# A change to a kernel

A Trainium2 kernel in Tile. Each change is traced through the code before it is run; then its result is given, and at the end why.

## The inputs

From the reference program:

~~~python
D_MODEL = 1024
BATCH = 1
SEQ = 128
DEPTH = 1
DEC_BATCH = 1
DEC_SEQ = 512
PAST_LEN = 128
GRID_W = 64
N_HEADS = 16
N_KV_HEADS = 4
HEAD_DIM = 64
ATT_WIDTH = N_HEADS * HEAD_DIM
KV_WIDTH = N_KV_HEADS * HEAD_DIM
CONV_WIDTH = D_MODEL
CONV_K = 3
D_FF = 2816
Q_BLOCK = 128
ROPE_THETA = 10000.0
AXIS_DIM = HEAD_DIM // 2
N_ADA = 6
EPS = 1e-6
IN_SPLITS = (ATT_WIDTH, KV_WIDTH, KV_WIDTH, CONV_WIDTH, CONV_WIDTH, CONV_WIDTH, D_MODEL, D_MODEL)
IN_WIDTH = 3 * CONV_WIDTH + ATT_WIDTH + 2 * KV_WIDTH + 2 * D_MODEL
kernel_name = "hybrid_diffusion_prefix_gqa_shortconv_step"
_drawn_inputs = setup_inputs
def setup_inputs(seed: int = 0) -> dict:
    key = jax.random.key(seed)
    ks = jax.random.split(key, 24)
    f32 = jnp.float32
    nrm = lambda k, shape, s: (jax.random.normal(k, shape, f32) * s)
    gain = lambda k, shape: 1.0 + 0.05 * jax.random.normal(k, shape, f32)
    return {
        "x_prompt": nrm(ks[0], (BATCH, SEQ, D_MODEL), 1.0),
        "x_sample": nrm(ks[1], (DEC_BATCH, DEC_SEQ, D_MODEL), 1.0),
        "cache_k": nrm(ks[2], (DEC_BATCH, DEPTH, PAST_LEN, N_KV_HEADS, HEAD_DIM), 1.0),
        "cache_v": nrm(ks[3], (DEC_BATCH, DEPTH, PAST_LEN, N_KV_HEADS, HEAD_DIM), 1.0),
        "c": nrm(ks[4], (DEC_BATCH, D_MODEL), 1.0),
        "c_ctx": nrm(ks[5], (D_MODEL,), 1.0),
        "w_ada": nrm(ks[6], (DEPTH, D_MODEL, N_ADA * D_MODEL), 0.5 * D_MODEL ** -0.5),
        "b_ada": nrm(ks[7], (DEPTH, N_ADA * D_MODEL), 0.01),
        "g_pre1": gain(ks[8], (DEPTH, D_MODEL)),
        "g_post1": gain(ks[9], (DEPTH, D_MODEL)),
        "g_pre2": gain(ks[10], (DEPTH, D_MODEL)),
        "g_post2": gain(ks[11], (DEPTH, D_MODEL)),
        "w_in": nrm(ks[12], (DEPTH, D_MODEL, IN_WIDTH), D_MODEL ** -0.5),
        "q_norm": gain(ks[13], (DEPTH, HEAD_DIM)),
        "k_norm": gain(ks[14], (DEPTH, HEAD_DIM)),
        "w_att_out": nrm(ks[15], (DEPTH, ATT_WIDTH, D_MODEL), ATT_WIDTH ** -0.5),
        "conv_w": nrm(ks[16], (DEPTH, CONV_K, CONV_WIDTH), CONV_K ** -0.5),
        "w_conv_out": nrm(ks[17], (DEPTH, CONV_WIDTH, D_MODEL), CONV_WIDTH ** -0.5),
        "w_o": nrm(ks[18], (DEPTH, D_MODEL, D_MODEL), D_MODEL ** -0.5),
        "w_up": nrm(ks[19], (DEPTH, D_MODEL, 2 * D_FF), D_MODEL ** -0.5),
        "conv_ffn": nrm(ks[20], (DEPTH, CONV_K, 2 * D_FF), CONV_K ** -0.5),
        "w_down": nrm(ks[21], (DEPTH, D_FF, D_MODEL), D_FF ** -0.5),
    }
def setup_inputs(seed=0):
    import zlib
    import numpy as np
    out = dict(_drawn_inputs(seed))
    spreads = {}
    factors = {'cache_k': 8.0,
     'cache_v': 8.0,
     'b_ada': 3.529,
     'g_post1': 3.463,
     'g_pre2': 2.903,
     'g_post2': 3.943,
     'q_norm': 8.0}
    for name, (base, spread) in spreads.items():
        noise = np.random.default_rng([zlib.crc32(name.encode()), seed]).standard_normal(out[name].shape)
        drawn = base * np.exp(spread * noise) if base else spread * noise
        out[name] = __import__('jax').numpy.asarray(drawn.astype(out[name].dtype))
    for name, factor in factors.items():
        out[name] = (out[name] * factor).astype(out[name].dtype)
    return out
~~~

## The kernel

This version passes the check below. Parts that the changes do not touch are left out, as marked.

~~~python
import math
from contextlib import ExitStack
import numpy as np
import concourse.bass as bass
import concourse.tile as tile
from concourse import mybir
from concourse.masks import make_identity
from concourse._compat import with_exitstack
F32 = mybir.dt.float32
F32R = mybir.dt.float32r
AF = mybir.ActivationFunctionType
ALU = mybir.AluOpType
# ... lines 13 to 16 left out
NTOK = 640
# ... lines 18 to 20 left out
NKV = 4
# ... lines 22 to 24 left out
HALF = NCOL // 2
# ... lines 26 to 53 left out
def trunk_layer(ctx, tc, x_prompt, x_sample, cache_k, cache_v, c, c_ctx, w_ada, b_ada, g_pre1, g_post1, g_pre2,
# ... lines 55 to 57 left out
    V, S, G, PE = nc.vector, nc.scalar, nc.gpsimd, nc.tensor
# ... lines 59 to 67 left out
    const = ctx.enter_context(tc.tile_pool(name="const", bufs=1))
    wp = ctx.enter_context(tc.tile_pool(name="wp", bufs=3))
    ra = ctx.enter_context(tc.tile_pool(name="ra", bufs=1))
    dp = ctx.enter_context(tc.tile_pool(name="dp", bufs=1, space=bass.MemoryType.DRAM))
    early = ExitStack()
    ps = early.enter_context(tc.tile_pool(name="ps", bufs=3, space=bass.MemoryType.PSUM))
# ... lines 74 to 76 left out
    def nm(s):
        cnt[0] += 1
        return f"{s}_{cnt[0]}"
    def region(pool, tag, shape, dtype, name):
        return pool.tile([128] + shape, dtype, tag=tag, name=name)
    def ps2():
        return ps.tile([128, 1024], F32, tag="s2", name=nm("s2"), bufs=3)
    def ps1():
        return psa.tile([128, 512], F32, tag="s1", name=nm("s1"), bufs=2)
# ... lines 86 to 90 left out
    def raw_tile():
        return wp.tile([128, 1024], F32, tag="raw", name=nm("raw"), bufs=3)
    class Unit:
        def __init__(self, parts, n):
            self.parts, self.n = parts, n
        def at(self, k, c0=0, cols=None):
            a = k * self.n + c0
            return tuple(x[:, a:a + (self.n if cols is None else cols)] for x in self.parts)
    def split(raw, eng):
        n = raw.shape[1]
        hi = wp.tile([128, 1024], F32R, tag="whi", name=nm("whi"), bufs=3)
        lo = wp.tile([128, 1024], F32R, tag="wlo", name=nm("wlo"), bufs=3)
        S.activation(hi[:, :n], raw, AF.Copy)
        eng.tensor_tensor(out=lo[:, :n], in0=raw, in1=hi[:, :n].bitcast(F32), op=ALU.subtract)
        return hi, lo
    def fetch(i):
        while len(state["raw"]) < min(i, len(units), state["limit"]):
# ... lines 108 to 111 left out
            state["raw"].append(raw)
    def cut_upto(m, eng=V):
        while len(state["cut"]) < min(m, len(units), state["limit"]):
            w, k0, nk, c0, n = units[len(state["cut"])]
            raw = state["raw"][len(state["cut"])]
            state["cut"].append(Unit(split(raw[:, :nk * n], eng), n))
    def next_unit(eng=V):
        i = state["next"]
        state["next"] += 1
        fetch(i + 3)
        cut_upto(i + 2, eng)
        return state["cut"][i]
    def mm3(out, ah, al, bh, bl, start, stop):
        PE.matmul(out, ah, bh, start=start, stop=False)
        PE.matmul(out, ah, bl, start=False, stop=False)
        PE.matmul(out, al, bh, start=False, stop=stop)
    def gemm_block(out, unit, xh, xl, blk):
        b0, b1 = BLKS[blk]
        for k in range(KT):
            wh, wl = unit.at(k)
            mm3(out[:, OFF + b0:OFF + b1], wh, wl, xh[:, k, b0:b1], xl[:, k, b0:b1], k == 0, k == KT - 1)
    def gemm(xh, xl):
        unit, out = next_unit(), ps2()
        for blk in range(2):
            gemm_block(out, unit, xh, xl, blk)
        return out[:, OFF:OFF + NTOK]
    ident = const.tile([128, 128], F32, name="ident")
    make_identity(nc, ident)
    sel = const.tile([128, 32], F32, name="sel")
    V.reduce_sum(sel, ident.rearrange("p (j c) -> p c j", c=32), axis=AX.X)
    mhalf = const.tile([128, 8], F32, name="mhalf")
    G.memset(mhalf, -0.5)
    s32 = const.tile([128, 32 * KT + 30], F32, name="s32")
    G.memset(s32, 0.0)
    svec = s32[:, 0:32 * KT].rearrange("p (k c) -> p k c", c=32)
    feat = const.tile([128, 120], F32, name="feat")
    F_B, F_PRE1, F_POST1, F_PRE2, F_POST2, F_CONV = 16, 64, 72, 80, 88, 96
# ... lines 149 to 154 stand in the diff
    UL = region(ra, "r1", [KT, NTOK], F32R, "UL")
    def rstd_of(ssq, n, inv, pool):
        var = pool.tile([128, n], F32, tag=f"var{n}", name=nm("var"), bufs=NT)
        r = pool.tile([128, n], F32, tag=f"rstd{n}", name=nm("rstd"), bufs=NT)
        G.tensor_scalar(out=var, in0=ssq, scalar1=inv, scalar2=EPS, op0=ALU.mult, op1=ALU.add)
        G.tensor_tensor(out=r, in0=var, in1=mhalf[:, :n], op=ALU.pow)
        return r
    def ada_load(raw, c0):
        nc.sync.dma_start(raw.rearrange("p (k c) -> p k c", c=128), w_ada[:, c0:c0 + 128].rearrange("(k p) c -> p k c", p=128))
    def ada_mm(out, raw, row=0, start=True, stop=True):
        for k in range(KT):
            j = 32 * (k % 4)
            PE.matmul(out[j:j + 32, :], s32[:, 32 * k + 30 - row:32 * k + 62 - row], raw[:, k * 128:(k + 1) * 128], start=start and k < 4,
                      stop=stop and k >= 4, tile_position=(0, j))
    ada_raw = {}
    def ada2_load(i):
        ada_raw[i] = raw_tile()
        ada_load(ada_raw[i], (2, 4, 3, 5)[i // KT] * D + (i % KT) * 128)
    def ada2_mm(i, p=None):
        p = (ps1() if p is None else p)[:, 0:128]
        for n in range(2):
            ada_mm(p, ada_raw[2 * i + n], 2 * ((2 * i + n) % 16), n == 0, n == 1)
        return p
    def ada2_keep(i, p, acc):
        a = acc[:, i // KT * 128:i // KT * 128 + 128]
        if i % KT == 0:
            V.tensor_copy(a, p)
        else:
            V.tensor_tensor(out=a, in0=a, in1=p, op=ALU.add)
    def ada2_fold(acc):
        p = ps1()
        for i in range(2):
            PE.matmul(p[:, 32 * i:32 * i + 32], acc[:, i * 128:(i + 1) * 128], sel, start=True, stop=True)
# ... lines 188 to 195 left out
    def mod_rows(i0, n, pool, pt):
        m = n * 2 * KT
        PE.transpose(pt[0:m, 0:128], mod[:, i0:i0 + n].rearrange("p i r f -> p (i r f)"), ident)
        mrow = pool.tile([64, 128], F32, tag="mrow", name=nm("mrow"), bufs=1)
        V.tensor_copy(mrow[0:m, :], pt[0:m, 0:128])
# ... lines 201 to 205 left out
    kvp_ = atts.enter_context(tc.tile_pool(name="kv", bufs=1))
    fixed = ctx.enter_context(ExitStack())
    fixed.enter_context(tc.manual_schedule(engines={mybir.EngineType.PE, mybir.EngineType.Activation, mybir.EngineType.DVE}))
    with tc.tile_pool(name="pro", bufs=2) as pro, tc.manual_schedule(engines={mybir.EngineType.SP}):
# ... lines 210 to 212 left out
        for _ in range(WARM):
            PE.transpose(wps[:, 0:128], ident, ident)
        def load_rows(srcs, eng):
            rows = pro.tile([72, 128], F32, tag="rows", name=nm("rows"), bufs=2)
            n = 0
            for src in srcs:
                m = src.shape[0] * src.shape[1] // 128
                eng.dma_start(rows[n:n + m, :], src.rearrange("o (k p) -> (o k) p", p=128))
                n += m
            return rows[0:n, :]
# ... lines 223 to 225 left out
        def araw_tile():
            return pro.tile([128, 1024], F32, tag="araw", name=nm("araw"), bufs=4)
# ... lines 228 to 237 left out
        ada_loads(0, [araw_tile() for _ in range(2)])
        fetch(1)
        ada_loads(1, [araw_tile() for _ in range(2)])
        fetch(3)
        def features():
            ptr = ps1()
            PE.transpose(ptr[:, 0:72], rows1, ident[0:72, 0:72])
# ... lines 245 to 254 left out
        def square(t):
            junk = pro.tile([128, D], F32, tag="junk", name=nm("junk"), bufs=1)
            ssq = pro.tile([128, 1], F32, tag="ssq", name=nm("ssq"), bufs=NT)
            S.activation(junk, XT[:, t, :], AF.Square, accum_out=ssq)
            rs[t] = rstd_of(ssq, 1, 1.0 / D, pro)
        def normal(t):
            xns[t] = pro.tile([128, D], F32, tag="xn", name=nm("xn"), bufs=XB)
            V.tensor_scalar(out=xns[t], in0=XT[:, t, :], scalar1=rs[t], scalar2=None, op0=ALU.mult)
        def x_turn(t):
            p = xps[t] = ps2()
            for k in range(KT):
                PE.transpose(p[:, k * 128:(k + 1) * 128], xns[t][:, k * 128:(k + 1) * 128], ident)
        def x_copy(t, hf):
            src = xps[t].rearrange("p (k c) -> p k c", c=128)[:, 4 * hf:4 * hf + 4]
            dst = xT[:, 4 * hf:4 * hf + 4, t * 128:(t + 1) * 128]
            if t > 0 and hf == 0:
                S.activation(dst, src, AF.Copy)
            else:
                V.tensor_copy(dst, src)
        def ada1_mm(g, i):
# ... lines 275 to 278 left out
            for k in range(KT):
                j, raw, m = 32 * (k % 4), araws[g][i * n + k * n // KT], k % (KT // n) * 128 * n
                PE.matmul(out[j:j + 32, :], s32[:, 32 * k + 30:32 * k + 62], raw[:, m:m + 128 * n], start=k < 4, stop=k >= 4,
                          tile_position=(0, j))
        def ada1_copy(g):
            n = len(GROUPS[g])
            es[g] = pro.tile([128, 512], F32, tag="e", name=nm("e"))
            S.activation(es[g][:, 0:256 * n], pas[g][:, 0:256 * n], AF.Copy)
        def ada1_fold(g):
            n, pa = len(GROUPS[g]), pas[g]
            for i in range(2 * n):
                PE.matmul(pa[:, 2 * i:2 * i + 2], es[g][:, i * 128:(i + 1) * 128], sel[:, 0:2], start=True, stop=True)
# ... lines 291 to 295 left out
        def modulate(f):
            u = pro.tile([128, NTOK], F32, tag="u", name=nm("u"))
# ... lines 298 to 300 left out
            S.activation(UH[:, f, :], u, AF.Copy)
            V.tensor_tensor(out=UL[:, f, :], in0=u, in1=UH[:, f, :].bitcast(F32), op=ALU.subtract)
        def kv_mm(f, ts):
            for t in ts:
                sl = slice(t * 128, (t + 1) * 128)
                mm3(kvp[t], UH[:, f, sl], UL[:, f, sl], *state["cut"][f].at(0), f == 0, f == KT - 1)
# ... lines 307 to 310 left out
        VV = kvp_.tile([128, 6, 256], F32, name="VV")
        def k_turn(t, kd, p):
            for h in range(4):
                PE.transpose(p[:, h * 128:(h + 1) * 128], kd[:, h].rearrange("p s d -> p (s d)"), ident)
        def k_done(t, p):
# ... lines 316 to 318 left out
            S.activation(kh, p, AF.Copy)
            V.tensor_tensor(out=kl, in0=p, in1=kh.bitcast(F32), op=ALU.subtract)
# ... lines 321 to 352 left out
        kv01, kv23, kv4a = ps2(), ps2(), ps2()
# ... lines 354 to 362 left out
        for f in range(KT):
# ... lines 364 to 370 left out
            if f == 2:
                nc.sync.dma_start(VV[:, 0, :], cache_v.rearrange("t h d -> t (h d)"))
# ... lines 373 to 385 left out
            if f == 0:
                ada_loads(3, [XT[:, 4, :]] + [araw_tile() for _ in range(3)])
            kv_mm(f, (0, 1))
            if f + 1 < KT:
                g = {0: 1, 1: 2, 3: 3, 5: 4, 6: 5}.get(f)
                if g:
                    ada1_fold(g)
                modulate(f + 1)
            else:
                cut_upto(10)
            kv_mm(f, (2, 3, 4))
            if f == KT - 3:
                V.tensor_scalar(out=gains[0], in0=gains[0], scalar1=HD ** -0.5, scalar2=None, op0=ALU.mult)
                for i in range(2):
                    for a in range(2):
                        V.tensor_tensor(out=tabs[i][:, :, 0, a * 32:a * 32 + 32], in0=rt[:, :, 0, a * 32:a * 32 + 32],
                                        in1=gains[i][:, :, a * 32:a * 32 + 32].broadcast_to((128, 4, 32)), op=ALU.mult)
                        for hf in range(2):
                            d0, s0 = a * 32 + hf * 16, a * 32 + (1 - hf) * 16
                            V.tensor_tensor(out=tabs[i][:, :, 1, d0:d0 + 16], in0=rt[:, :, 1, d0:d0 + 16],
                                            in1=gains[i][:, :, s0:s0 + 16].broadcast_to((128, 4, 16)), op=ALU.mult)
            if f == KT - 2:
                cut_upto(9)
                p = ps1()
                k_turn(5, ck, p)
                k_done(5, p)
                ptr = ps1()
                PE.transpose(ptr[:, 0:48], rows2, ident[0:48, 0:48])
                V.tensor_copy(feat[:, 72:120], ptr[:, 0:48])
                V.tensor_scalar(out=feat[:, F_POST1:F_POST2 + KT], in0=feat[:, F_POST1:F_POST2 + KT], scalar1=D ** 0.5, scalar2=None,
                                op0=ALU.mult)
# ... lines 417 to 422 stand in the diff
        def rotate(pz, t, i, out, tm, eng=G):
            z = pz.rearrange("p (h d) -> p h d", d=HD)
            if t == 0:
                V.tensor_tensor(out=out, in0=z, in1=gains[i].broadcast_to((128, 4, HD)), op=ALU.mult)
                return
            z5, t5 = z.rearrange("p h (a s e) -> p h a s e", a=2, s=2), tm.rearrange("p h (a s e) -> p h a s e", a=2, s=2)
            sn = tabs[i][:, t - 1, 1, :].rearrange("p (a s e) -> p a s e", a=2, s=2)
            for hf in range(2):
                V.tensor_tensor(out=t5[:, :, :, hf, :], in0=z5[:, :, :, 1 - hf, :],
                                in1=sn[:, :, hf, :].unsqueeze(1).broadcast_to((128, 4, 2, 16)), op=ALU.mult)
            V.tensor_tensor(out=out, in0=z, in1=tabs[i][:, t - 1:t, 0, :].broadcast_to((128, 4, HD)), op=ALU.mult)
            eng.tensor_tensor(out=out, in0=out, in1=tm, op=ALU.add)
        def squares(pz):
            sq = at.tile([128, 4, HD], F32, tag="z", name=nm("sq"), bufs=ZB)
            S.activation(sq, pz.rearrange("p (h d) -> p h d", d=HD), AF.Square)
            return sq
        def factors(sq, rstd):
            ssq = at.tile([128, 4], F32, tag="ssq", name=nm("ssq"), bufs=NT)
            V.reduce_sum(ssq, sq, axis=AX.X)
            G.tensor_scalar(out=ssq, in0=ssq, scalar1=1.0 / HD, scalar2=EPS, op0=ALU.mult, op1=ALU.add)
            G.tensor_tensor(out=rstd, in0=ssq, in1=mhalf[:, :4], op=ALU.pow)
        QH, QL, rq, qfs = {}, {}, {}, {}
        def q_begin(g):
            rq[g] = at.tile([128, NT, 4], F32, tag="rq", name=nm("rq"), bufs=2)
            QH[g], QL[g] = (at.tile([128, 2, NTOK], F32R, tag=x, name=nm(x), bufs=2) for x in ("QH", "QL"))
        def q_part(pz, g, t, ks):
            sl = slice(t * 128, (t + 1) * 128)
            for k in ks:
                mm3(pz, UH[:, k, sl], UL[:, k, sl], *state["cut"][KT + 2 * g + k // 4].at(k % 4), k == 0, k == KT - 1)
        def q_rotate(pz, g, t, eng=G):
            tm = at.tile([128, 4, HD], F32, tag="z", name=nm("zt"), bufs=ZB)
            qf = qfs[g, t] = at.tile([128, 4, HD], F32, tag="qf", name=nm("qf"), bufs=2)
            rotate(pz, t, 0, qf, tm, eng)
        def q_turn(g, t, p=None):
            p = ps1() if p is None else p
            for i in range(2):
                PE.transpose(p[:, i * 128:(i + 1) * 128], qfs[g, t][:, 2 * i:2 * i + 2].rearrange("p h d -> p (h d)"), ident)
            src = p[:, 0:256].rearrange("p (i c) -> p i c", i=2)
            qh, ql = (x[g][:, :, t * 128:(t + 1) * 128] for x in (QH, QL))
            S.activation(qh, src, AF.Copy)
            def low():
                V.tensor_tensor(out=ql, in0=src, in1=qh.bitcast(F32), op=ALU.subtract)
            return low
        def q_turn_both(g):
            p = ps2()
            for t in range(2):
                for i in range(2):
                    PE.transpose(p[:, 512 * t + i * 128:512 * t + (i + 1) * 128], qfs[g, t][:, 2 * i:2 * i + 2].rearrange("p h d -> p (h d)"),
# ... lines 471 to 473 left out
            def parts():
                S.activation(qh, src, AF.Copy)
                V.tensor_tensor(out=ql, in0=src, in1=qh.bitcast(F32), op=ALU.subtract)
            return parts
        def scores(outs, g, pi, qs, kh, kl, ks):
            for n, (kk, q) in enumerate(((kh, QH[g]), (kl, QH[g]), (kh, QL[g]))):
                for h in range(2):
                    rows = slice(64 * h, 64 * h + 64)
                    PE.matmul(outs[h], q[rows, pi, qs], kk[rows, g, ks], start=n == 0, stop=n == 2, tile_position=(64 * h, 0))
# ... lines 483 to 506 left out
            ring_used(2)
            return lambda: ada2_keep(i, p, acc)
        ring_load(3)
        warm = at.tile([128, 1], F32, name="warm", bufs=1)
        S.activation(warm, mhalf[:, 0:1], AF.Exp)
        kds, kfs, rks, sqs, pzs = {}, {}, {}, {}, {}
        def k_rotate(t):
            if t in (0, 2):
                room = wide([128, 2, NKV, HD], "room")
                kf, tm = room[:, 0], room[:, 1]
                kds[t] = wide([128, NKV, 2, HD], "room")
            else:
                room = at.tile([128, 5, 256], F32, tag="PT", name=nm("room"), bufs=3)
                kf, tm = (room[:, i, :].rearrange("p (h d) -> p h d", d=HD) for i in range(2))
                kds[t] = room[:, 2:4, :].rearrange("p a (b s d) -> p (a b) s d", s=2, d=HD)
            kfs[t] = kf
            rks[t] = at.tile([128, 4], F32, tag="rk", name=nm("rk"), bufs=NT)
            rotate(kvp[t][:, 0:256], t, 1, kf, tm, V if t in (1, 3) else G)
        def k_copies(t):
            sqs[t] = squares(kvp[t][:, 0:256])
            S.activation(VV[:, 5 if t == 0 else t, :], kvp[t][:, 256:512], AF.Copy)
        def k_factors(t):
            factors(sqs.pop(t), rks[t])
        def k_double(t):
            if t == 1:
                for i in range(2):
                    G.tensor_tensor(out=kds[t][:, :, i, :], in0=kfs[t], in1=rks[t].unsqueeze(2).broadcast_to((128, NKV, HD)), op=ALU.mult)
                return
# ... lines 535 to 540 stand in the diff
            p = ps2()[:, 0:512]
            k_turn(t, kds[t], p)
            k_done(t, p)
        def q_first(t):
            pzs[t] = ps1()[:, 0:256]
            q_part(pzs[t], 0, t, range(KT))
        def q_rotate_first(t):
            q_rotate(pzs[t], 0, t, V)
            sqs["q", t] = squares(pzs[t])
        def q_factors(t):
            factors(sqs.pop(("q", t)), rq[0][:, t, :])
        PT = {}
        def small(tag, n=1, bufs=4):
            return at.tile([128, n], F32, tag=tag, name=nm(tag), bufs=bufs)
        def cut_hi(i):
            raw = state["raw"][i]
            hi, lo = (wp.tile([128, 1024], F32R, tag=x, name=nm(x), bufs=3) for x in ("whi", "wlo"))
            S.activation(hi, raw, AF.Copy)
            def low(a=0, b=1024):
                V.tensor_tensor(out=lo[:, a:b], in0=raw[:, a:b], in1=hi[:, a:b].bitcast(F32), op=ALU.subtract)
                if b == 1024:
                    ring_used(1)
            state["cut"].append(Unit((hi, lo), units[i][4]))
            return low
        class Step:
            def __init__(self, g, place=None):
                self.g, self.place = g, place
                self.ctx = place is None
                self.pr = {}
                if self.ctx:
                    p = ps2().rearrange("p (h i c) -> p h i c", h=2, c=128)
                    for i in range(2):
                        scores([p[:, h, i, :] for h in range(2)], g, i, slice(0, 128), KCH, KCL, slice(0, 128))
                    self.sc = p[:, :, 0:2, :].rearrange("p h i c -> p i h c")
                else:
                    qh, pi, qi = place
                    q0 = NCTX + qh * 256 + qi * 128
                    both = [ps2(), ps2()]
                    for b0, b1 in BLKS:
                        scores([x[:, OFF + b0:OFF + b1] for x in both], g, pi, slice(q0, q0 + 128), KH, KL, slice(b0, b1))
                    self.sc = [x[:, OFF:OFF + NTOK] for x in both]
            def most(self, h):
                if self.ctx:
                    self.mx = small("mxc", 4, 1)
                    V.tensor_reduce(out=self.mx.rearrange("p (i h) -> p i h", h=2), in_=self.sc, axis=AX.X, op=ALU.max, negate=True)
                    V.tensor_tensor(out=self.mx, in0=self.mx, in1=rq[self.g][:, 0, :], op=ALU.mult)
                    return
                qh, pi, qi = self.place
                mx = small("mx")
                V.tensor_reduce(out=mx, in_=self.sc[h], axis=AX.X, op=ALU.max, negate=True)
                rs = rq[self.g][:, 1 + 2 * qh + qi, 2 * pi + h:2 * pi + h + 1]
                V.tensor_tensor(out=mx, in0=mx, in1=rs, op=ALU.mult)
                self.pr[h] = (mx, rs)
            def exps(self, h):
                if self.ctx:
                    pr, self.sm = at.tile([128, 4, 128], F32, tag="pr", name=nm("pr"), bufs=4), small("smc", 4, 1)
                    for i in range(4):
                        S.activation(pr[:, i, :], self.sc[:, i // 2, i % 2, :], AF.Exp, bias=self.mx[:, i:i + 1],
                                     scale=rq[self.g][:, 0, i:i + 1], accum_out=self.sm[:, i:i + 1])
                    self.pr = pr
                    return
                mx, rs = self.pr[h]
                pr, sm = wide([128, NTOK]), small("sm")
                S.activation(pr, self.sc[h], AF.Exp, bias=mx, scale=rs, accum_out=sm)
                self.pr[h] = (pr, sm)
            def shares(self, h):
                if self.ctx:
                    V.reciprocal(self.sm, self.sm)
                    G.tensor_tensor(out=self.pr, in0=self.pr, in1=self.sm.unsqueeze(2).broadcast_to((128, 4, 128)), op=ALU.mult)
                    return
                pr, sm = self.pr[h]
                V.reciprocal(sm, sm)
# ... lines 613 to 618 stand in the diff
                        PE.transpose(p[:, i * 128:(i + 1) * 128], self.pr[:, i, :], ident)
                    dst = PT[self.g, "c"] = at.tile([128, 4, 128], F32, tag="PT", name=nm("PT"), bufs=3)
                    return lambda: S.activation(dst, p[:, 0:512].rearrange("p (h c) -> p h c", c=128), AF.Copy)
                qh, pi, qi = self.place
                for k in range(5):
                    PE.transpose(p[:, k * 128:(k + 1) * 128], self.pr[h][:, k * 128:(k + 1) * 128], ident)
                if qi == 0:
                    PT[self.g, qh, pi, h] = at.tile([128, 5, 256], F32, tag="PT", name=nm("PT"), bufs=3)
                dst = PT[self.g, qh, pi, h][:, :, qi * 128:(qi + 1) * 128]
                src = p[:, 0:640].rearrange("p (k c) -> p k c", c=128)
# ... lines 629 to 634 stand in the diff
                for h in range(4):
                    o = 64 * (h % 2)
                    PE.matmul(pv[o:o + 64, (h // 2) * 128:(h // 2) * 128 + 128], VV[:, 5, vcol], pt[:, h, :], start=True, stop=True,
                              tile_position=(0, o))
                dst, lo = AH[:, 2 * g:2 * g + 2, 0:128], AL[:, 2 * g:2 * g + 2, 0:128]
                src = pv[:, 0:256].rearrange("p (h c) -> p h c", c=128)
            else:
                qh, pi = divmod(pair, 2)
                pts = [PT.pop((g, qh, pi, h)) for h in range(2)]
                for k in range(5):
                    for h in (0, 1):
                        PE.matmul(pv[64 * h:64 * h + 64, 0:256], VV[:, k, vcol], pts[h][:, k, :], start=k == 0, stop=k == 4,
                                  tile_position=(0, 64 * h))
                q0 = NCTX + qh * 256
                dst, lo = AH[:, 2 * g + pi, q0:q0 + 256], AL[:, 2 * g + pi, q0:q0 + 256]
                src = pv[:, 0:256]
            return (lambda: S.activation(dst, src, AF.Copy),
                    lambda: V.tensor_tensor(out=lo, in0=src, in1=dst.bitcast(F32), op=ALU.subtract))
        def gate_part(p, c0, c1, ks):
            for k in ks:
                mm3(p, *state["cut"][16].at(k), UH[:, k, c0:c1], UL[:, k, c0:c1], k == 0, k == KT - 1)
        q_first(0)
        k_rotate(0)
        k_copies(0)
        k_rotate(2)
        k_factors(0)
        k_copies(2)
        k_rotate(4)
# ... lines 663 to 673 left out
        keep = ada_use(0, ps2())
        p = ps2()[:, 0:512]
# ... lines 676 to 694 left out
        q_part(pz, 0, 3, range(4))
        last = Step(0)
        last.most(0)
        k_into(1)
        k_into(3)
        low = q_turn(0, 2)
        low()
        q_part(pz, 0, 3, range(4, KT))
        last.exps(0)
        last.shares(0)
        def third(pz=pz):
            q_factors(2)
            q_rotate(pz, 0, 3)
            sq = squares(pz)
            after2.append(lambda: factors(sq, rq[0][:, 3, :]))
        after1, after2 = [], []
        n_ada, halves = 1, []
        q_begin(1)
        CUTS = {(0, 1): 10, (0, 2): 11, (0, 8): 12, (1, 2): 13, (1, 8): 14, (2, 2): 15, (2, 8): 16, (3, 6): 17}
        for g in range(NKV):
            if g and g + 1 < NKV:
                q_begin(g + 1)
            for i in range(0 if g else 1, 9):
                low1, low2, late_hi, end = [], [], [], []
                st = Step(g) if i == 0 else Step(g, ((i - 1) // 4, (i - 1) // 2 % 2, (i - 1) % 2))
                first = {0: (g, 2), 5: (g, 4)}.get(i)
                then = {2: (g, 3), 5: (g + 1, 0), 7: (g + 1, 1)}.get(i)
                if then and then[0] == NKV:
                    then = None
                if first:
                    low1.append(q_turn(*first))
                if i == 2:
                    hi, lo = values(g)
                    hi()
                    low1.append(lo)
                for h in range(1 if st.ctx else 2):
                    st.most(h)
                    st.exps(h)
                start, second = g == 0 and i == 1, g == 0 and i == 2
                if start:
                    low1.append(third)
                for f in low1 + ([] if second else halves):
                    f()
                if not second:
                    halves = []
                qt = None
                if g + 1 < NKV and i in (3, 5, 7):
                    qt = (g + 1, (i - 3) // 2)
                elif i == 0 or i == (2 if g else 1):
                    qt = (g, 3 if i == 0 else 4)
                blk = (i - 3) // 2 if g + 1 == NKV and i in (3, 5, 7) else None
                if i in (4, 6, 8) or (i == 1 and g):
                    hi, lo = values(*((g - 1, 3) if i == 1 else (g, (i - 4) // 2)))
                    late_hi.append(hi)
                    low2.append(lo)
                if qt:
                    pz = ps1()[:, 0:256]
                    q_part(pz, *qt, range(4))
                if blk is not None:
                    c0, c1 = 256 * blk, min(256 * blk + 256, NTOK)
                    pz = ps1()[:, 0:c1 - c0]
                    gate_part(pz, c0, c1, range(4))
                st.shares(0)
                for f in after1:
                    f()
                copy = last.turned(0)
                if last.ctx:
                    copy()
                else:
                    copy(i == 2 or (qt is None and blk is None))
# ... lines 765 to 771 left out
                if blk is not None:
                    gate_part(pz, c0, c1, range(4, KT))
                if not st.ctx:
                    st.shares(1)
                if second:
                    copy = last.turned(1)
                    low2.append(q_turn(*then))
                    copy()
                if (g, i) in CUTS:
                    low = cut_hi(CUTS[g, i])
                    if start:
                        halves = [low]
                    elif i == 2:
                        low2 += halves
                        low2.append(lambda low=low: low(0, 512))
                        halves = [lambda low=low: low(512, 1024)]
                    else:
                        end.append(low)
# ... lines 790 to 795 left out
                if not last.ctx and not second:
# ... lines 797 to 803 left out
                if qt and not start:
                    def rotation(pz=pz, qt=qt):
                        q_rotate(pz, *qt)
                        sq = squares(pz)
                        after2.append(lambda: factors(sq, rq[qt[0]][:, qt[1], :]))
                    if i == 2:
                        after1.append(rotation)
                    else:
                        rotation()
                if blk is not None:
                    S.activation(gate0[:, c0:c1], pz, AF.Copy)
# ... lines 815 to 817 left out
        gate1 = ps2()
        def gate1_part(blk, ks):
            b0, b1 = BLKS[blk]
            for k in ks:
                mm3(gate1[:, OFF + b0:OFF + b1], *state["cut"][17].at(k), UH[:, k, b0:b1], UL[:, k, b0:b1], k == 0, k == KT - 1)
# ... lines 823 to 831 left out
        hi, lo = values(NKV - 1, 3)
        hi()
        lo()
        gate1_part(1, range(4, KT))
    atts.close()
    rb = ctx.enter_context(tc.tile_pool(name="rb", bufs=1))
# ... lines 838 to 840 left out
    sm_ = ctx.enter_context(tc.tile_pool(name="sm", bufs=2))
    S.activation(MA[:, KT - 1, :], gate1[:, OFF:OFF + NTOK], AF.Sigmoid)
    single.close()
    pools = [ctx.enter_context(tc.tile_pool(name="pa", bufs=1, side="right", space=bass.MemoryType.PSUM))]
    def bank(i):
        if i >= 2 and len(pools) == 1:
            early.close()
            pools.append(ctx.enter_context(tc.tile_pool(name="pb", bufs=1, space=bass.MemoryType.PSUM)))
        return pools[i >= 2].tile([128, 512], F32, tag=f"b{i}", name=nm(f"b{i}"))
    cut, raws, pair, TT = {}, {}, {}, {}
    def hi_of(key, raw, to=None):
        n = raw.shape[1]
        if to is None:
            to = tuple(wp.tile([128, 1024], F32R, tag=x, name=nm(x), bufs=3)[:, :n] for x in ("whi", "wlo"))
        cut[key] = (raw, *to)
        S.activation(to[0], raw, AF.Copy)
    def lo_of(key):
        raw, hi, lo = cut[key]
        V.tensor_tensor(out=lo, in0=raw, in1=hi.bitcast(F32), op=ALU.subtract)
    def block(out, key, half, right, start, stop):
        _, hi, lo = cut[key]
        wh, wl = (y[:, half * 512:half * 512 + 512] for y in (hi, lo))
        th, tl = TT[right]
        for k in range(4):
            ws = slice(k * 128, (k + 1) * 128)
            for n, (p, q) in enumerate(((wh, th), (wh, tl), (wl, th))):
                PE.matmul(out, p[:, ws], q[:, k, :], start=start and k == 0 and n == 0, stop=stop and k == 3 and n == 2,
                          skip_group_check=True)
    def temp(tag):
        return sm_.tile([128, HALF], F32, tag=tag, name=nm(tag), bufs=1)
    def copied(j, tag, b, n=HALF):
        t = pair[j, tag] = temp(tag)[:, 0:n]
        S.activation(t, pair[j][b], AF.Copy)
    def added(dst, j, tag, b):
        V.tensor_tensor(out=dst, in0=pair[j][b], in1=pair.pop((j, tag)), op=ALU.add)
    def minus(out, a, b):
        V.tensor_tensor(out=out, in0=a, in1=b, op=ALU.subtract)
    def minus_both(out, a, b):
        V.scalar_tensor_tensor(out=out, in0=a, scalar=-1.0, in1=b, op0=ALU.mult, op1=ALU.subtract)
# ... lines 880 to 895 left out
    def whole(out, name):
        hi, lo = TT["m" + name]
        V.tensor_tensor(out=out, in0=hi.bitcast(F32), in1=lo.bitcast(F32), op=ALU.add)
    def right_of(name, x):
        hi, lo = TT["m" + name]
        S.activation(hi, x, AF.Copy)
        V.tensor_tensor(out=lo, in0=x, in1=hi.bitcast(F32), op=ALU.subtract)
# ... lines 903 to 906 left out
    def plain_gemm(n, hi, lo, xh, xl):
        outs = []
        for h, (b0, b1) in enumerate(BLKS):
            outs.append(bank((2 * n + h) % 8)[:, 0:HT])
            for k in range(KT):
                ws = slice(k * 128, (k + 1) * 128)
                mm3(outs[h], hi[:, ws], lo[:, ws], xh[:, k, b0:b1], xl[:, k, b0:b1], k == 0, k == KT - 1)
# ... lines 914 to 923 left out
        raw = raws[key] = raw_tile()
# ... lines 925 to 933 left out
        s1, s2, s3, s4 = (MS[:, i * 512:(i + 1) * 512] for i in range(4))
# ... lines 935 to 946 left out
    def mix(m, extra):
        d0, d1 = mrows(m)
        nxt = m + 1 if m + 1 < NP else None
        pair["m", m] = tuple(bank((3 * m + i) % 8)[:, 0:HT] for i in range(3))
        def step(x):
            b = 1 if x == "A12" else 2 if x in ("S1", "S4") else 0
            part, half = PLACE[x]
            block(pair["m", m][b], ("m", m, part), half, "m" + RIGHT[x], x in ("A11", "A12", "S1"), True)
# ... lines 955 to 999 left out
    def mix_last(m):
        S.activation(mrows(m)[1][:, 0:HT], pair["m", m][0], AF.Copy)
# ... lines 1002 to 1006 left out
    for j in range(KT):
# ... lines 1008 to 1023 left out
        outs = plain_gemm(j, *unit.parts, AH, AL)
        for out, (b0, b1) in zip(outs, BLKS):
            if j < 2:
                times(MA[:, j, b0:b1], out, MA[:, KT - 2 + j, b0:b1])
            else:
                S.activation(MA[:, j, b0:b1], out, AF.Copy)
# ... lines 1030 to 1041 left out
        S.activation(x, x, AF.Sigmoid, scale=sign)
    def b_hi(i, x):
        S.activation(BH[:, i, :], x, AF.Copy)
    def b_lo(i, x):
        minus(BL[:, i, :], x, BH[:, i, :].bitcast(F32))
    for m, (x, i) in enumerate(PAIRS):
        ex = {}
        def also(slot, f, *args):
            ex.setdefault(slot, []).append(lambda: f(*args))
        before = PAIRS[m - 1] if m else (None, None)
        e, o = 2 * before[1] if m else 0, 2 * before[1] + 1 if m else 0
        if before[0] in ("GA", "GC"):
# ... lines 1054 to 1059 left out
        elif before[0] == "X":
# ... lines 1061 to 1063 left out
            also(1, lambda: S.activation(y0, c0, AF.Copy, scale=taps_of(e)[1]))
            also(1, lambda: S.activation(y1, c1, AF.Copy, scale=taps_of(o)[1]))
# ... lines 1066 to 1084 left out
    for j in range(KT):
# ... lines 1086 to 1093 left out
        _, hi, lo = cut["v", j]
        outs = plain_gemm(j + 2, hi, lo, BH, BL)
# ... lines 1096 to 1098 left out
        V.tensor_tensor(out=sg, in0=sg, in1=MA[:, j, :], op=ALU.add)
        mh, ml = MH[j // 4][:, j % 4, :], ML[j // 4][:, j % 4, :]
        S.activation(mh, sg, AF.Copy)
# ... lines 1102 to 1105 left out
    UFS = [x[:, 0:4 * NCOL].rearrange("p (k c) -> p k c", c=NCOL) for x in r7]
# ... lines 1107 to 1121 left out
    def right_hi(name, src, a=0, b=HALF):
        S.activation(TT[name][0][:, :, a:b], QUAD[src][:, :, a:b], AF.Copy)
    def right_lo(name, src, a=0, b=HALF):
        V.tensor_tensor(out=TT[name][1][:, :, a:b], in0=QUAD[src][:, :, a:b], in1=TT[name][0][:, :, a:b].bitcast(F32), op=ALU.subtract)
    def bload(dst, which, row):
        r0 = (which * 2 + row) * KT
        nc.sync.dma_start(dst.rearrange("p (f c) -> p f c", c=128),
# ... lines 1129 to 1136 left out
    def ffn_taps(p):
        for i, a, b in cuts:
            PE.transpose(p[:, a:b], rows3[0:b - a, i, :], ident[0:b - a, 0:b - a])
        V.tensor_copy(cffn, p[:, 0:132])
        neg = cffn.rearrange("p (d o) -> p d o", d=3)[:, :, NJ:]
        V.tensor_scalar(out=neg, in0=neg, scalar1=-1.0, scalar2=None, op0=ALU.mult)
    PA, PB, ssq, roots = {}, {}, {}, {}
    def sq_a(t):
        ssq[t] = sm_.tile([128, 3], F32, tag="ssq", name=nm("ssq"), bufs=NT)
        S.activation(TX[:, 4, 0:512], PA[t], AF.Square, accum_out=ssq[t][:, 0:1])
        G.tensor_scalar(out=ssq[t][:, 0:1], in0=ssq[t][:, 0:1], scalar1=D * EPS, scalar2=None, op0=ALU.add)
    def scaled(t, i):
        cs = slice(i * 512, (i + 1) * 512)
        V.tensor_tensor(out=TX[:, 2 + t % 2, cs], in0=(PA, PB)[i][t], in1=WR[:, 1 if t == 0 else 0, cs], op=ALU.mult)
    def root(t, ssum, add):
        r = roots[t] = sm_.tile([128, 1], F32, tag="root", name=nm("root"))
        if add is None:
# ... lines 1154 to 1162 left out
        V.scalar_tensor_tensor(out=h, in0=TX[:, 2 + t % 2, :], scalar=roots[t], in1=h, op0=ALU.mult, op1=ALU.add)
# ... lines 1164 to 1168 left out
        V.tensor_scalar(out=TX[:, t % 2, :], in0=WR[:, 2 + t % 3, :], scalar1=roots[t], scalar2=None, op0=ALU.mult)
# ... lines 1170 to 1172 left out
    def turn2(t, hf):
        p = turned[t, hf] = bank((t, 5 if t == 0 else t - 1)[hf])
        for k in range(4):
            PE.transpose(p[:, k * 128:(k + 1) * 128], TX[:, t % 2, (4 * hf + k) * 128:(4 * hf + k + 1) * 128], ident)
    def modulated(t, hf):
        row = 1 if t == 0 else 0
        c0 = 1 if t == 0 else 2 + t * 128
        for k in range(4):
            f = 4 * hf + k
            dst, src = UFS[hf][:, k, c0:c0 + 128], turned[t, hf][:, k * 128:(k + 1) * 128]
            sc, sh = mod[:, 1, row, f:f + 1], mod[:, 2, row, f:f + 1]
            if k < 3 - hf:
                S.activation(dst, src, AF.Identity, scale=sc, bias=sh)
            else:
                V.tensor_scalar(out=dst, in0=src, scalar1=sc, scalar2=sh, op0=ALU.mult, op1=ALU.add)
# ... lines 1188 to 1193 left out
    def up_load(dst, o):
        nc.sync.dma_start(dst.rearrange("p (k c) -> p k c", c=128), w_up[:, o * 128:(o + 1) * 128].rearrange("(k p) c -> p k c", p=128))
# ... lines 1196 to 1214 left out
    def plain_copy(j, tok, i):
        dst = crows(j)[i][:, tok * HALF:(tok + 1) * HALF]
        S.activation(dst, plain_out[j, tok, i], AF.Copy, scale=(1.0, -1.0)[i])
# ... lines 1218 to 1231 left out
    def product(j, x):
        b = 1 if x in ("A12", "S1", "S4") else 0
        part, half = PLACE[x]
        block(pair[j][b], (j, part), half, RIGHT[x], x in ("A11", "A12", "S1"), True)
# ... lines 1236 to 1241 left out
    def tap_mid(j, i):
        y, o = acts(j)[0][i], i * NJ + j
        S.activation(y, crows(j)[i][:, 1:1 + NACT], AF.Copy, scale=cffn[:, 44 + o:45 + o])
# ... lines 1245 to 1254 left out
        V.tensor_tensor(out=ys[0], in0=ys[0], in1=ys[1], op=ALU.mult)
        if j < NJ - 4:
            nc.sync.dma_start(actd[j], ys[0])
    def act_hi(j):
        ys, parts = acts(j)
        S.activation(parts[0], ys[0], AF.Copy)
    def act_lo(j, eng=V):
        ys, parts = acts(j)
        eng.tensor_tensor(out=parts[1], in0=ys[0], in1=parts[0].bitcast(F32), op=ALU.subtract)
# ... lines 1264 to 1266 left out
            raw = dn["raw"][q] = raw_tile()
            nc.sync.dma_start(raw.rearrange("p (k c) -> p k c", c=512),
                              w_down[q * 256:(q + 1) * 256, 0:512].rearrange("(k p) c -> p k c", p=128))
    def down_hi(q):
        if "wd" not in room:
            room["wd"] = rb.tile([128, 2, 1024], F32R, tag="r7b", name="WD")
        S.activation(room["wd"][:, 0, :], dn["raw"][q], AF.Copy)
    def down_lo(q, eng=V):
        hi, lo = (room["wd"][:, i, :] for i in range(2))
        eng.tensor_tensor(out=lo, in0=dn["raw"][q], in1=hi.bitcast(F32), op=ALU.subtract)
# ... lines 1277 to 1279 left out
    def down(k, late=False):
        if dn["pms"] is None:
# ... lines 1282 to 1287 left out
        for n, (i, h) in enumerate(((0, 0), (0, 1), (1, 0))):
            for t in range(NT):
                c0 = 0 if t == 0 else 1 + t * 128
                PE.matmul(dn["pms"][t], acts(k)[1][i][:, c0:c0 + 128], w[h], start=False, stop=n == 2 and k == NJ - 1)
    def strassen(j):
        f, nxt = j - FLAG, j + 1 if j + 1 < NJ else None
        g = NJ - FLAG if nxt is None else None
        cg, cv = crows(j)
        pair[j] = tuple(bank(n)[:, 0:HALF] for n in BANKS[j])
# ... lines 1297 to 1365 left out
    def last_copy(j):
        S.activation(crows(j)[1][:, 0:HALF], pair[j][0], AF.Copy)
# ... lines 1368 to 1371 left out
        raw = raws["o", q] = raw_tile()
# ... lines 1373 to 1378 left out
    for q in range(4):
        us.append(next_unit())
# ... lines 1381 to 1401 left out
        for t in range(NT):
            if q == 0:
                PA[t] = bank(t)
            for k in (2 * q, 2 * q + 1):
                sl = slice(t * 128, (t + 1) * 128)
                mm3(PA[t], MH[k // 4][:, k % 4, sl], ML[k // 4][:, k % 4, sl], *us[q].at(k % 2), k == 0, k == KT - 1)
    KORDER = (0, 1, 2, 3, 6, 7, 4, 5)
    def wo_step(t, i):
        k = KORDER[i]
        sl = slice(t * 128, (t + 1) * 128)
        if i == 0:
            PB[t] = bank(5 + t % 3)
        mm3(PB[t], MH[k // 4][:, k % 4, sl], ML[k // 4][:, k % 4, sl], *half[k // 2].at(k % 2), i == 0, i == KT - 1)
# ... lines 1415 to 1545 left out
    def act_of(k):
        ahead = 2 if k < 6 else 5
        act_fetch(k + 3 + ahead)
        while got[1] < min(k + ahead, NJ - 4):
            c = got[1] % 8
            S.activation(AHB[:, c, :], AFB[:, c, :], AF.Copy)
            V.tensor_tensor(out=ALB[:, c, :], in0=AFB[:, c, :], in1=AHB[:, c, :].bitcast(F32), op=ALU.subtract)
            got[1] += 1
        return AHB[:, k % 8, :], ALB[:, k % 8, :]
    def finish(n, t, pm):
        row = 1 if t == 0 else 0
        cs = slice(n * 512, (n + 1) * 512)
        S.activation(JK[:, t % 2, :], pm, AF.Square, accum_out=ssqs[:, t, n:n + 1])
        V.tensor_tensor(out=EX[:, t, cs], in0=pm, in1=G2[:, row, cs], op=ALU.mult)
# ... lines 1560 to 1566 left out
        for i in range(2):
            cs = slice(i * 512, (i + 1) * 512)
# ... lines 1569 to 1572 left out
    def again(i, ts):
        k = NJ - 4 + i
        for t in ts:
            wd_step(pms[t], t, acts(k)[1], us[i // 2].at(i % 2), i == 0, False)
# ... lines 1577 to 1580 left out
    us.append(state["cut"][state["next"]])
# ... lines 1582 to 1600 left out
    pms.append(bank(BANKS[NJ - 1][0]))
# ... lines 1602 to 1611 left out
    us.append(next_unit())
# ... lines 1613 to 1624 left out
    for q in range(NU):
        us.append(next_unit())
        for k in (2 * q, 2 * q + 1):
            av[k] = act_of(k)
            if q < NU - tail:
                for t in range(NT):
                    wd_step(pms[t], t, av[k], us[2 + q].at(k % 2), False, False)
    for t in range(NT):
        for k in range(2 * (NU - tail), 2 * NU):
            wd_step(pms[t], t, av[k], us[2 + k // 2].at(k % 2), False, k == 2 * NU - 1)
# ... lines 1635 to 1639 left out
def kernel(**inputs):
# ... lines 1641 to 1650 left out
    for name, a in arrays.items():
        args.append(nc.dram_tensor(name, a.shape, _mybir.dt.from_np(a.dtype), kind="ExternalInput").ap())
    for i, (shape, dtype) in enumerate(_OUTS):
        dt = _mybir.dt.from_np(_np.dtype(dtype))
        args.append(nc.dram_tensor(f"out_{i}_dram", shape, dt, kind="ExternalOutput").ap())
# ... lines 1656 to 1659 left out
~~~

## The check

Each version is built for the chip and then run in the instruction-level simulator with its race detector on. The run must end, and the outputs must be finite and agree with the reference within bounds. A version can fail by a data race, a semaphore race, a deadlock, NaN or inf, wrong values, a read of memory that it has not written, or a refusal by the build. The simulator fills memory that was never written with NaN and refuses most reads of bytes that still belong to an earlier tile. Tile gives a tile its slot at its first write; tiles of one tag take their slots in the order in which the code first writes them, while other ready work may be reordered; a deadlock over slots is found when the kernel is built.

## Change 1, to the kernel above

~~~diff
--- before.py
+++ after.py
@@ -149,6 +149,7 @@
     scsh = const.tile([128, KT, 4], F32, name="scsh")
     mod = const.tile([128, 4, 2, KT], F32, name="mod")
     bct = dp.tile([64, 128], F32, name="bct")
+    vd = dp.tile([128, 256], F32, name="vd")
     hd = dp.tile([NT, 128, D], F32, name="hd")
     actd = dp.tile([NJ, 128, NACT], F32, name="actd")
     UH = region(ra, "r0", [KT, NTOK], F32R, "UH")
@@ -417,6 +418,7 @@
         state["next"] = KT
     AH = region(ra, "r2", [KT, NTOK], F32R, "AH")
     AL = region(ra, "r3", [KT, NTOK], F32R, "AL")
+    VR = AL[:, 6:8, :].rearrange("p k c -> p (k c)")[:, 0:1024].bitcast(F32).rearrange("p (j c) -> p j c", j=4)
     with tc.tile_pool(name="att", bufs=2) as at:
         def wide(shape, s="pr"):
             return at.tile(shape, F32, tag="pr", name=nm(s), bufs=4)
@@ -535,6 +537,9 @@
             for h in range(NKV):
                 S.activation(kds[t][:, h], kfs[t][:, h:h + 1, :].broadcast_to((128, 2, HD)), AF.Copy, scale=rks[t][:, h:h + 1])
             if t == 0:
+                nc.sync.dma_start(vd, VV[:, 5, :])
+                for i in range(4):
+                    nc.sync.dma_start(VR[32 * i:32 * i + 32], vd.rearrange("(j a) c -> a j c", a=32))
                 nc.sync.dma_start(new_v.rearrange("t h d -> t (h d)"), VV[:, 5, :])
                 nc.sync.dma_start(new_k, kds[t][:, :, 0, :])
         def k_into(t):
@@ -613,6 +618,9 @@
                 G.tensor_tensor(out=pr, in0=pr, in1=sm.broadcast_to((128, NTOK)), op=ALU.mult)
                 self.pr[h] = pr
             def turned(self, h):
+                if self.ctx and self.g < 3:
+                    dst = PT[self.g, "c"] = at.tile([128, 4, 128], F32, tag="PT", name=nm("PT"), bufs=3)
+                    return lambda: V.transpose(dst.rearrange("p h c -> p (h c)"), self.pr.rearrange("p h c -> p (h c)"))
                 p = ps2()
                 if self.ctx:
                     for i in range(4):
@@ -629,6 +637,25 @@
                 return lambda v=False: V.tensor_copy(dst, src) if v else S.activation(dst, src, AF.Copy)
         def values(g, pair=None):
             vcol = slice(g * HD, (g + 1) * HD)
+            if pair is None and g < 3:
+                pt = PT.pop((g, "c")).rearrange("p (i h) (j b) -> p h j i b", h=2, b=32)
+                pq = [ps2() for _ in range(2)]
+                for j in range(4):
+                    for i in range(4):
+                        rows = slice(32 * i, 32 * i + 32)
+                        for h in range(2):
+                            PE.matmul(pq[i // 2][64 * h:64 * h + 64, 512 * (i % 2):512 * (i % 2) + 64], VR[rows, j, vcol], pt[rows, h, j],
+                                      start=j == 0, stop=j == 3, tile_position=(32 * i, 64 * h))
+                dsts, lows = ([x[:, 2 * g:2 * g + 2, 64 * n:64 * n + 64].rearrange("p i (q b) -> p q i b", b=32) for n in range(2)]
+                              for x in (AH, AL))
+                srcs = [p.rearrange("p (q c) -> p q c", q=2)[:, :, 0:64].rearrange("p q (i b) -> p q i b", b=32) for p in pq]
+                def high():
+                    for n in range(2):
+                        S.activation(dsts[n], srcs[n], AF.Copy)
+                def low():
+                    for n in range(2):
+                        V.tensor_tensor(out=lows[n], in0=srcs[n], in1=dsts[n].bitcast(F32), op=ALU.subtract)
+                return high, low
             pv = ps1()
             if pair is None:
                 pt = PT.pop((g, "c"))
~~~

### Trace

**Step 1. The hunks.**
- Hunk 1 adds the DRAM tile `vd` [128, 256] F32 to pool `dp`.
- Hunk 2 makes `VR` an F32 view of `AL[:, 6:8, :]`, its first 1024 of 1280 columns, seen as [128, 4, 256].
- Hunk 3, in the `t == 0` branch, sends `VV[:, 5, :]` to `vd` and then four times into `VR`, 32 partitions each.
- Hunk 4: `turned` for a context step with g < 3 uses `V.transpose` into a `PT` tile and takes no `ps2()`.
- Hunk 5: `values(g)` with g < 3 takes two `ps2()` tiles instead of one `ps1()`. It issues 32 matmuls of K = 32, M = 64, N = 64, and returns `high` and `low`.

**Step 2. Bytes of `vd` and `VR`.** `AL[:, 6:8, :]` is 2 × 640 contiguous words per partition, so slicing 0:1024 stays inside. The load writes `VR[32i + a, j, c]` from `vd[32j + a, c]`, for i = 0..3. Every quadrant i thus holds all 128 value rows as four blocks j. `VV[:, 5, :]` is written by `k_copies(0)` through `5 if t == 0 else t`, ahead of this branch. Source and destination are both F32, so the SP queue is asked for no cast. Both DMA hops go through tiles, which Tile tracks.

Does `AL` get overwritten while `VR` is needed? Rows 6 and 7 are written only when 2g + pi ≥ 6, so g = 3. The first such write is `values(3)` at g = 3, i = 2. The last `VR` read is `values(2)` at g = 2, i = 2. The lifetimes are separate in code order.

**Step 3. Is a 32×32 block transpose enough?** The Trainium skill's VectorE page says the engine's transpose works on independent 32×32 blocks rather than on 128×128. With `pr[32i + b, n, 32j + a]`, the block result is `dst[32i + a, n, 32j + b]`. Partition quadrant i still belongs to query block i, and its rows are key offset a in key block j. The matmul uses `VR[rows, j, vcol]`, which is V[32j + a], against `pt[rows, h, j]`, which is [32, 2, 32] over head pair and b. Summing j = 0..3 covers all 128 keys. First trip j = 0, i = 0 covers keys 0–31 and queries 0–31; last trip j = 3, i = 3 covers keys 96–127 and queries 96–127. The arithmetic matches the old product.

**Step 4. Output placement.** `srcs[n]` has columns (q, i, b) at 512q + 32i + b, where q is the query block within n and i the head pair. `dsts[n]` puts these at token 64n + 32q + b of row 2g + i. Block 2n + q is the i of the matmul loop, so the two agree. Head 2·pair + h lands on partitions 64h, as the old `o = 64 * (h % 2)` did. Each pattern has three free dimensions, as `z5` in `rotate` has.

**Step 5. Accumulation bits and collisions.** Do the interleaved groups clear one another? There are eight (i, h) groups. Their regions are tile i // 2, bank i % 2, and two quadrants chosen by h. That gives 2 × 2 × 2 = 8 distinct bank and quadrant sets. The skill's PSUM page limits a start flag's clearing to one bank and the written quadrants, so no group hits another. It also warns about different row tiles writing one bank together. Here each row tile 32i has its own bank, so that warning does not apply. Tile position (32i, 64h) agrees with the operand start 32i and output start 64h.

**Step 6. Are there slots for two more `ps2` tiles?** `ps2()` has `bufs=3`, two banks each. Trip g = 0, i = 2 runs as follows.
- `st = Step(g, (0, 0, 1))` is not a context step, so `both = [ps2(), ps2()]` holds the scores, called A and B here. Their matmuls are written first. At best one slot remains.
- `if i == 2: hi, lo = values(g)` follows. `pq[0]` can take the third slot. At j = 0, i = 2 the loop first writes `pq[1]`, a fourth live tile. It needs A or B back.
- A is released after its readers: `st.most(0)` and `st.exps(0)`. B waits for `st.most(1)` and `st.exps(1)`. All come later, in `for h in range(1 if st.ctx else 2)`.
- Between them stands `hi()`, called at once. It puts two `S.activation` reads of `pq[0]` and `pq[1]` ahead of `st.exps(0)`.

**Step 7. Can the scalar engine get to `exps` first?** `fixed.enter_context(tc.manual_schedule(engines={PE, Activation, DVE}))` was entered before the prologue, on a stack separate from the prologue's SP schedule. It keeps these three engines in the written order. No printed line closes `fixed` before the attention loop. In the written order, ACT meets `high` first. Its first half needs `pq[0]` finished, including j = 1..3. Those matmuls come after the first `pq[1]` write on PE.

The cycle is therefore: `pq[1]` waits for A's slot; A's release waits for `exps(0)`; `exps(0)` waits behind `high` on ACT; `high` waits for the matmuls into `pq[1]`. VectorE running `most` does not help, because `exps` also reads the scores. The old code took `pv = ps1()`, from the other pool, so `hi()` never depended on a score slot.

**Step 8. Could A or B be absent?** i = 2 gives place (0, 0, 1) for every g, so two score tiles are always held there. The saving in hunk 4 removes a `ps2` at i = 1, which is not one of the two tiles held at i = 2. The demand is four against three. The same collision would recur for g = 1 and g = 2.

**Step 9. Remaining places.** `AL` is now first written by the `VR` DMA, earlier than before. The previous tile of tag `r3` is in left-out lines. `vd` is 128 KiB of DRAM, with nothing on chip. The new `PT` tile replaces one of the same tag and shape.

**Step 10. Weighing.** Layout, values and PSUM regions hold up. The slot cycle at g = 0, i = 2 does not depend on timing, given ACT in written order. The builder should find that no slot for `pq[1]` can be granted. The reservation is that `fixed` might be closed in an unseen line, which would let `exps` move ahead. The forecast is a deadlock over the `s2` slots.

Verdict before the run: it deadlocks (chance of passing: 9 in 100).

### Result

The version deadlocked.

~~~text
DeadlockException: Deadlock detected!
Tile raw_192_1184 (needed by I-1185, InstDMACopy from kernel.py::164) is waiting for a slot of tag 'raw' of pool 'wp' (bufs=3); all of that tag's slots are held by raw_103_697, raw_131_844, raw_132_846.
Tile s2_178_1100 (needed by I-1105, InstMatmult from kernel.py::647) is waiting for a slot of tag 's2' of pool 'ps' (bufs=3); all of that tag's slots are held by s2_175_1085, s2_176_1086, s2_177_1099.
If the tiles on a line above must be live at the same time, raise bufs= for their tag or give some of them another tag.
  line 1683, in kernel: with _tile.TileContext(nc, schedule_with_timeline_sim=True) as tc:
~~~

## Trying a fix

Steps 6 and 7 already found it: `s2_178_1100` is `pq[1]`, first written by I-1105, while `s2_175_1085` and `s2_176_1086` are the two score tiles and `s2_177_1099` is `pq[0]`. The waiting `raw_192_1184` line is likely a consequence behind the blocked TensorE.

~~~diff
--- before.py
+++ after.py
@@ -744,4 +744,8 @@
             for i in range(0 if g else 1, 9):
                 low1, low2, late_hi, end = [], [], [], []
+                if i == 2:
+                    hi, lo = values(g)
+                    hi()
+                    lo()
                 st = Step(g) if i == 0 else Step(g, ((i - 1) // 4, (i - 1) // 2 % 2, (i - 1) % 2))
                 first = {0: (g, 2), 5: (g, 4)}.get(i)
@@ -751,8 +755,4 @@
                 if first:
                     low1.append(q_turn(*first))
-                if i == 2:
-                    hi, lo = values(g)
-                    hi()
-                    low1.append(lo)
                 for h in range(1 if st.ctx else 2):
                     st.most(h)
~~~

At i = 2 the pair `pq` is now written and read by `hi` and `lo` before `Step` asks for scores. The first score tile can take the third slot, the second one follows the release of `pq`; no reader stands behind the scores. `PT[g, "c"]` is written at i = 1, and the order of `ps1` tiles stays. A fault hidden so far in the early `VR` write or the block transpose remains the main risk. Chance of passing: 77 in 100.

The patched version passed the check.

The run confirms that issuing `values(g)`, `hi()` and `lo()` before `Step` cures the slot cycle, and that no hidden fault showed in this check; the patched version was not run on a chip. The `VR` layout, block transpose and early load passed together, unproven singly. For g < 3 one score tile now waits for a `pq` release. `g == 3`, which takes `ps1()`, moved without need. The patch touches no `raw` tile and the build then passes, which supports reading the `raw_192_1184` wait as a consequence.

## Why change 1 failed

The deciding rule is the slot count together with the fixed order of `manual_schedule`: a tile's first write must not need a slot whose last reader is written, on the same ordered engine, behind an instruction that waits for that tile. The counts come from the code, and the message confirms them.

On a chip. The build stops while the instructions are being ordered, so no program exists and nothing reaches a chip.

The trace in hindsight. One side remark is false. Step 4: "Each pattern has three free dimensions, as `z5` in `rotate` has". `z5` is `"p h a s e"`, four free dimensions; only its slice `z5[:, :, :, 1 - hf, :]` has three.

Steps 6 and 7 decide the case and hold. Step 7 rested on left-out lines for `fixed` staying open; the deadlock supports that reading. Step 9 left the earlier tile of tag `r3` open. The patched version keeps `VR`, `vd`, the block transpose and the matmul layout, which settles those for the check only.

To carry over. When a change moves work to a tag whose slots are already held by tiles awaiting readers, count the tiles live at that point. If they exceed the slots, see whether the readers that would free a slot must wait, through a fixed engine order or a dependency, for something that needs the new tile.
